# A change to a kernel

A Trainium2 kernel in raw Bass. Each change is traced through the code before it is run; then its result is given, and at the end why.

## The inputs

From the reference program:

~~~python
D_MODEL = 1024
BATCH = 1
SEQ = 256
DEPTH = 2
GRID_W = 64
CTX_LEN = 256
N_MIXERS = 4
DIFF_MIXER = 0
NA_MIXER = 1
GQA_MIXER = 2
CONV_MIXER = 3
HEAD_DIM = 64
ATTN_SCALE = HEAD_DIM ** -0.5
DIFF_HEADS = D_MODEL // (2 * HEAD_DIM)
NA_HEADS = D_MODEL // HEAD_DIM
NA_WR = 8
NA_WC = 16
NA_QC = 16
NA_KC = NA_QC + NA_WC
GQA_Q_HEADS = D_MODEL // HEAD_DIM
GQA_KV_HEADS = 4
GQA_GROUP = GQA_Q_HEADS // GQA_KV_HEADS
ROPE_THETA = 10000.0
Q_BLOCK = 128
CONV_WIDTH = 3
N_EXPERTS = 16
N_GROUPS = 4
GROUP_SIZE = N_EXPERTS // N_GROUPS
GROUP_SCORE_TOPK = 2
TOPK_GROUPS = 1
TOP_K = 2
EXPERT_FF = 512
NORM_EPS = 1e-6
NEG_INF = -1e30
kernel_name = 'hybrid_interleaved_diffusion_trunk_shared_router_moe'
_drawn_inputs = setup_inputs
def setup_inputs(seed: int = 0) -> dict:
    key = jax.random.key(seed)
    keys = iter(jax.random.split(key, 64))
    def nrm(shape, scale):
        return jax.random.normal(next(keys), shape, jnp.float32) * scale
    def gain(shape):
        return 1.0 + nrm(shape, 0.02)
    n_a, n_b, n_c, n_d = (len(range(m, DEPTH, N_MIXERS)) for m in range(N_MIXERS))
    d = D_MODEL
    fan = d ** -0.5
    return {
        'x': nrm((BATCH, SEQ, d), 1.0),
        'c': nrm((BATCH, d), 1.0),
        'ctx': nrm((BATCH, CTX_LEN, d), 1.0),
        'c_ctx': nrm((d,), 1.0),
        'ada_w': nrm((DEPTH, d, 6 * d), 0.5 * fan),
        'ada_b': nrm((DEPTH, 6 * d), 0.02),
        'norm1_g': gain((DEPTH, d)),
        'norm2_g': gain((DEPTH, d)),
        'final_norm_g': gain((d,)),
        'diff_w_qkv': nrm((n_a, d, 3 * d), fan),
        'diff_w_o': nrm((n_a, d, d), fan),
        'diff_lambda_q1': nrm((n_a, HEAD_DIM), 0.1),
        'diff_lambda_k1': nrm((n_a, HEAD_DIM), 0.1),
        'diff_lambda_q2': nrm((n_a, HEAD_DIM), 0.1),
        'diff_lambda_k2': nrm((n_a, HEAD_DIM), 0.1),
        'diff_subln_g': gain((n_a, 2 * HEAD_DIM)),
        'na_w_qkv': nrm((n_b, d, 3 * d), fan),
        'na_w_o': nrm((n_b, d, d), fan),
        'na_rpb': nrm((n_b, NA_HEADS, 2 * NA_WR - 1, 2 * NA_WC - 1), 0.1),
        'gqa_w_qkv': nrm((n_c, d, (GQA_Q_HEADS + 2 * GQA_KV_HEADS) * HEAD_DIM), fan),
        'gqa_w_o': nrm((n_c, GQA_Q_HEADS * HEAD_DIM, d), fan),
        'gqa_q_norm_g': gain((n_c, HEAD_DIM)),
        'gqa_k_norm_g': gain((n_c, HEAD_DIM)),
        'conv_w_in': nrm((n_d, d, 3 * d), fan),
        'conv_w': nrm((n_d, CONV_WIDTH, d), CONV_WIDTH ** -0.5),
        'conv_w_out': nrm((n_d, d, d), fan),
        'router_w': nrm((d, N_EXPERTS), fan),
        'router_bias': nrm((N_EXPERTS,), 0.01),
        'moe_w_gate': nrm((DEPTH, N_EXPERTS, d, EXPERT_FF), fan),
        'moe_w_up': nrm((DEPTH, N_EXPERTS, d, EXPERT_FF), fan),
        'moe_w_down': nrm((DEPTH, N_EXPERTS, EXPERT_FF, d), EXPERT_FF ** -0.5),
    }
def setup_inputs(seed=0):
    import zlib
    import numpy as np
    out = dict(_drawn_inputs(seed))
    spreads = {}
    factors = {'final_norm_g': 9.164, 'diff_subln_g': 3.757, 'na_rpb': 25.848}
    for name, (base, spread) in spreads.items():
        noise = np.random.default_rng([zlib.crc32(name.encode()), seed]).standard_normal(out[name].shape)
        drawn = base * np.exp(spread * noise) if base else spread * noise
        out[name] = jnp.asarray(drawn.astype(out[name].dtype))
    for name, factor in factors.items():
        out[name] = (out[name] * factor).astype(out[name].dtype)
    return out
~~~

## The kernel

This version passes the check below. Parts that the changes do not touch are left out, as marked.

~~~python
import math
from contextlib import ExitStack
import numpy as np
import concourse.bass as bass
from concourse import mybir
F32 = mybir.dt.float32
F32R = mybir.dt.float32r
I32 = mybir.dt.int32
ALU = mybir.AluOpType
ACT = mybir.ActivationFunctionType
X_AXIS = mybir.AxisListType.X
P = 128
D = 1024
KC = D // P
SEQ = 256
CTX = 256
LAYERS = 2
TILES = (SEQ + CTX) // P
CTX_TILES = CTX // P
GRID_W = 64
GRID_H = SEQ // GRID_W
HD = 64
# ... lines 23 to 26 left out
NA_WR, NA_WC = 8, 16
RPB_H, RPB_W = 2 * NA_WR - 1, 2 * NA_WC - 1
ROPE_THETA = 10000.0
LAMBDA_INIT = 0.8 - 0.6 * math.exp(-0.3 * 0)
N_EXP, N_GRP = 16, 4
GRP = N_EXP // N_GRP
FF = 512
# ... lines 34 to 46 stand in the diff
for _name, _n in CONST_PARTS:
    CONST_AT[_name] = (_at, _at + _n)
    _at += _n
CONST_COLS = _at
VEC_ROWS = {"c_ctx": (0, 8), "c": (8, 16), "norm1": (16, 32), "norm2": (32, 48), "subln": (48, 49)}
N_VEC = 49
def constants():
    t = np.zeros((P, CONST_COLS), np.float32)
    def put(name, a):
        lo, hi = CONST_AT[name]
        t[:, lo:hi] = a
    p = np.arange(P)
    put("ident", np.eye(P))
    mirrored = p // GRID_W * GRID_W + GRID_W - 1 - p % GRID_W
    put("mirror", mirrored[:, None] == p[None, :])
# ... lines 62 to 68 stand in the diff
    put("token", p[:, None] + P * np.arange(TILES) + 1)
    put("dest", p[:, None] + P * np.arange(2 * TILES) + 1)
    tok = np.arange(SEQ)
    inv = (np.float32(ROPE_THETA) ** (-np.arange(HD // 4, dtype=np.float32) / np.float32(HD // 4))).astype(np.float32)
# ... lines 73 to 83 left out
def build_trunk(nc, x, c, ctx, c_ctx, ada_w, ada_b, norm1_g, norm2_g, final_norm_g, diff_w_qkv, diff_w_o,
# ... lines 85 to 87 left out
    with ExitStack() as stack:
        def sb(name, shape, dt=F32):
            return stack.enter_context(nc.sbuf_tensor(name, shape, dt))
        def sem(name):
            return stack.enter_context(nc.semaphore(name))
        with ExitStack() as shared:
            def part(name, shape):
                return shared.enter_context(nc.sbuf_tensor(name, shape, F32R))
# ... lines 96 to 106 left out
        with nc.sbuf_tensor("expert_sets", [P, 2, 3, KC * STRIP], F32) as expert_sets:
# ... lines 108 to 113 left out
        cst = sb("cst", [P, CONST_COLS])
        resid = sb("resid", [P, TILES, D])
        qT = sb("qT", [P, KC, TILES * P])
        kT = sb("kT", [P, KC, TILES * P])
# ... lines 118 to 125 left out
        lam = sb("lam", [P, 8])
        subln = sb("subln", [P, 1])
        stat = sb("stat", [P, 4, 4 * DIFF_HEADS])
        att = sb("att", [P, 4, 8])
# ... lines 130 to 138 stand in the diff
        lam_in = val[:, 3, 0:4 * HD].rearrange("p (a b) -> p a b", b=HD)
        NORM_AT = {"1 of 0": 0, "sub": TILES, "2 of 0": TILES + 1, "1 of 1": 2 * TILES + 1, "2 of 1": 3 * TILES + 1}
        def norm_step(name):
            return NORM_AT[name] + 1
        def squares(name):
# ... lines 144 to 162 stand in the diff
        mod_dram = [nc.dram_tensor(f"mod_rows_{l}", [96, P], F32) for l in range(LAYERS)]
        def const(name, n=None):
            lo, hi = CONST_AT[name]
            return cst[:, lo:hi]
        ident = const("ident")
# ... lines 168 to 175 left out
        s_set = sem("fills_done")
# ... lines 177 to 225 left out
        s_ch = [sem(f"choices_{l}") for l in range(LAYERS)]
        s_rk = [sem(f"ranks_{l}") for l in range(LAYERS)]
        s_oh = [sem(f"slot_marks_{l}") for l in range(LAYERS)]
# ... lines 229 to 253 stand in the diff
        QKV = [diff_w_qkv, na_w_qkv]
        WO = [diff_w_o, na_w_o]
        ADA, ADA_QKV, ADA_ATT, ATT_STEP = 12, 4, 16, 3
        qkv_jobs, strips, at = [], [], []
        slot_of_next = 0
        for l in range(LAYERS):
# ... lines 260 to 264 left out
            def add(kind, j, entry, slot=None):
# ... lines 266 to 270 left out
            def add_qkv(g, slot=None):
                last = max(n for n, (gg, _) in enumerate(jobs) if gg == g)
# ... lines 273 to 295 left out
        def before_in_slot(l, slot, j):
            return max((i for i in range(j) if strips[l][i][4] == slot), default=None)
        def expert_slot(l, w):
# ... lines 299 to 304 stand in the diff
        qkv_pos = []
        for l in range(LAYERS):
            gs = list(dict.fromkeys(g for g, _ in qkv_jobs[l]))
            qkv_pos.append([(gs.index(g), sum(gg == g for gg, _ in qkv_jobs[l][:n]), g not in
# ... lines 309 to 311 left out
        def split_wo(eng, l, j):
            st = at[l]["wo", j]
            for half in range(2):
                ks = slice(half * KC // 2, (half + 1) * KC // 2)
                if eng is nc.scalar:
                    wait_strip(eng, l, st)
                    eng.wait_ge(s_sc[l], len(units[l]))
                    eng.copy(wo_high[:, j, ks], strip(l, st)[:, ks]).then_inc(s_whi, 1)
                else:
                    eng.wait_ge(s_whi, HALF_STRIPS * l + 12 + 2 * j + half + 1)
                    eng.tensor_tensor(w_low[:, strips[l][st][4], ks], strip(l, st)[:, ks], wo_high[:, j, ks],
                                      ALU.subtract).then_inc(s_wlo, 1)
        def split_out(eng, l, m):
            t = TILES_OF[l][m]
            for half in range(2):
                ks, cols = slice(half * KC // 2, (half + 1) * KC // 2), slice(t * P, (t + 1) * P)
                if eng is nc.scalar:
                    eng.wait_ge(s_oc[l], 2 * m + half + 1)
# ... lines 330 to 367 left out
        STREAM_BANKS = [(0, 1, 2, 3), (2, 3, 6, 7)]
# ... lines 369 to 406 left out
        NT = [len(t) for t in TILES_OF]
# ... lines 408 to 410 left out
        block = stack.enter_context(nc.Block())
        @block.sync
        def _(sp):
# ... lines 414 to 422 left out
            def load_strip(l, j):
                src, g, _, _, slot = strips[l][j]
                last = before_in_slot(l, slot, j)
                if last is not None:
                    _, _, used, value, _ = strips[l][last]
                    sp.wait_ge(used, value)
                sp.dma_start(strip(l, j), src.rearrange("(k p) n -> p k n", p=P)[:, :, g * STRIP:(g + 1) * STRIP]) \
                    .then_inc(s_ld[l][slot], 16)
# ... lines 431 to 435 left out
            for i, v in enumerate((diff_lambda_q1, diff_lambda_k1, diff_lambda_q2, diff_lambda_k2)):
                sp.dma_start(lam_in[:, i, :], v.broadcast_to([P, HD])).then_inc(s_late, 16)
            sp.dma_start(rbias[:], router_bias.partition_broadcast(P)).then_inc(s_late, 16)
            sp.dma_start(rw[:], router_w.rearrange("(k p) e -> p k e", p=P)).then_inc(s_late, 16)
            def load_rows(l, targets):
                for dst, piece, s in targets:
                    src = bass.AP(mod_dram[l], (piece * KC * 2 + s) * P, [[0, P], [2 * P, KC], [1, P]])
                    sp.dma_start(dst.rearrange("p (k n) -> p k n", n=P), src).then_inc(s_rows, 16)
# ... lines 444 to 452 left out
                load_strip(0, j)
            def store_h(l, tiles):
                for n in tiles:
# ... lines 456 to 462 stand in the diff
                for w in ws:
                    _, _, used, value, _ = strips[l][before_in_slot(l, expert_slot(l, w), len(strips[l]))]
                    sp.wait_ge(used, value)
                    expert_weights(l, w, 0, 1)
            def load_experts(l):
                free = {0: [(s_we, 2 * NT[l])], 2: [(s_hst, 16 * NT[l]), (s_h2t, 2 * NT[l])], 1: [(s_lg, NT[l])]}
                for slot, waits in free.items():
                    w = [expert_slot(l, w) for w in range(3)].index(slot)
                    for used, value in waits:
                        sp.wait_ge(used[l], value)
                    sp.wait_ge(m_wl[l][w], 16)
                    expert_weights(l, w, 1, 0)
                for w in range(3):
                    sp.wait_ge(m_wl[l][w], 16)
                sp.wait_ge(m_wl[l][0], 32)
                sp.wait_ge(s_idx[l], 1)
# ... lines 479 to 496 stand in the diff
                    for k in range(2):
                        src = y_dram[l][k * TILES * P + m * P:k * TILES * P + (m + 1) * P, :]
                        sp.dma_start(val[:, 2 * (m % 2) + k], src).then_inc(s_yl[l][m % 2], 16)
# ... lines 500 to 503 left out
            first_expert(0, (0,))
            store_h(0, range(NT[0] - 1))
            first_expert(0, (1, 2))
# ... lines 507 to 514 stand in the diff
            for par in range(2):
                for h in range(NA_HEADS):
                    src = bass.AP(na_rpb.tensor, h * RPB_H * RPB_W + (NA_WR - 1 - 2 - par) * RPB_W + NA_WC - GRID_W,
                                  [[1, GRID_W], [RPB_W, 6], [1, GRID_W]])
                    sp.dma_start(bias[par * GRID_W:(par + 1) * GRID_W, h], src).then_inc(s_bias, 16)
# ... lines 520 to 528 left out
            _, n1 = load_experts(1)
# ... lines 530 to 533 left out
            sp.wait_ge(s_out, 16 * NT[1])
        @block.gpsimd
        def _(pool):
            def in_turn():
                pool.sem_inc(s_turn, 1)
            fills = [0]
            def fill(dst, value):
                fills[0] += 1
                pool.memset(dst, value).then_inc(s_set, 1)
                pool.wait_ge(s_set, fills[0])
            fill(cond[:], 0.0)
            fill(qT[HD:P], 0.0)
            fill(q_odd0[0:HD], 0.0)
            for l in range(LAYERS):
                pool.wait_ge(s_wm[l], 2 * NT[l])
# ... lines 549 to 600 stand in the diff
                    pool.wait_ge(s_small, 16 * VECTOR_LOADS)
                    pool.wait_ge(s_bias, 16 * 2 * NA_HEADS)
                    table = bias[:].rearrange("p h r c -> p (h r) c")
                    valid = const("valid").unsqueeze(1).to_broadcast([P, NA_HEADS * 6, GRID_W])
                    invalid = const("invalid").unsqueeze(1).to_broadcast([P, NA_HEADS * 6, GRID_W])
                    pool.tensor_tensor(table, table, valid, ALU.mult).then_inc(s_bias_done, 1)
                    pool.wait_ge(s_bias_done, 1)
                    pool.tensor_tensor(table, table, invalid, ALU.add).then_inc(s_bias_done, 1)
        @block.scalar
        def _(act):
            def square_rows(t, src, dst):
                act.activation(dst, src, ACT.Square, accum_out=stat[:, 0, t:t + 1]).then_inc(s_sq, 1)
            act.wait_ge(s_vec, 1)
            act.wait_ge(s_set, 1)
            for s in range(2):
                act.activation(cond[:, :, s], vec[:, 8 * s:8 * s + 8], ACT.Silu).then_inc(s_cond, 1)
            def copy_mod(a):
# ... lines 618 to 620 left out
                act.copy(mod_part(a), ps[:, mod_banks(a)[0]]).then_inc(s_adc, 1)
# ... lines 622 to 636 left out
            for l in range(LAYERS):
# ... lines 638 to 744 left out
                def turned_out(m):
# ... lines 746 to 748 left out
                    for hf in range(2):
                        act.wait_ge(s_ot[l], 2 * m + hf + 1)
                        dst = hT[:, 4 * hf:4 * hf + 4, t * P:(t + 1) * P]
                        src = ps[:, 4 + hf].rearrange("p (k t) -> p k t", t=P)
                        if l == 0:
                            act.activation(dst, src, ACT.Copy, scale=subln[:, 0:1]).then_inc(s_oc[l], 1)
                        else:
                            act.copy(dst, src).then_inc(s_oc[l], 1)
# ... lines 757 to 779 left out
                norm2(NT[l] - 1)
                turned_h(NT[l] - 1)
# ... lines 782 to 798 stand in the diff
                for m in range(2):
                    weigh_first(l, m)
# ... lines 801 to 810 left out
        def _(dve):
            steps = [0]
            def step(ins):
                steps[0] += 1
                ins.then_inc(s_v, 1)
                dve.wait_ge(s_v, steps[0])
# ... lines 817 to 820 left out
            tt, ts, stt = dve.tensor_tensor, dve.tensor_scalar, dve.scalar_tensor_tensor
# ... lines 822 to 865 left out
            for l in range(LAYERS):
# ... lines 867 to 1033 left out
                hi, lo = r3(3, nt * N_GRP, 2), r3(4, nt * N_GRP, 2)
# ... lines 1035 to 1060 left out
                step(tt(w4, rt[:, 8:10, 0:w], rt[:, 1, 0:w].unsqueeze(1).to_broadcast([P, 2, w]), ALU.mult))
                step(dve.tensor_reduce(wts[:, :, 0:nt], w4.rearrange("p i (a b) -> p i a b", b=N_EXP), X_AXIS, ALU.add))
                step(tt(rt[:, 6, 0:nt], wts[:, 0, 0:nt], wts[:, 1, 0:nt], ALU.add))
# ... lines 1064 to 1084 stand in the diff
                    step(tt(w4, rt[:, 2:4, 0:w], rt[:, 8 + k, 0:w].unsqueeze(1).to_broadcast([P, 2, w]), ALU.mult))
                    step(dve.tensor_reduce(rt[:, 13:15, nt * k:nt * (k + 1)],
                                           w4.rearrange("p i (a b) -> p i a b", b=N_EXP), X_AXIS, ALU.add))
                Q = 2 * nt
                slot = const("slot").unsqueeze(1).to_broadcast([P, Q, SLOTS])
                tt(oh_slot[:, 0:Q], slot, rt[:, 13, 0:Q].unsqueeze(2).to_broadcast([P, Q, SLOTS]), ALU.is_equal).then_inc(s_oh[l], 1)
                blk = const("block").unsqueeze(1).to_broadcast([P, Q, BLK_COLS])
                step(tt(oh_blk[:, 0, 0:Q], blk, rt[:, 14, 0:Q].unsqueeze(2).to_broadcast([P, Q, BLK_COLS]), ALU.is_equal))
# ... lines 1093 to 1122 stand in the diff
                for m in range(2):
                    add_experts(l, m)
                if l == 0:
                    for t in range(CTX_TILES):
                        norm1(1, t)
            dve.wait_ge(s_sq, squares("2 of 1") + 2 * NT[1] - 1)
# ... lines 1129 to 1132 left out
            for m, t in enumerate(TILES_OF[1]):
                stt(tokm[:, t], resid[:, t], stat[:, 3, t:t + 1], rows[:, 4], ALU.mult, ALU.mult).then_inc(s_fin, 1)
        @block.tensor
        def _(pe):
            def turn(dst, src, rows_n=P):
                return pe.transpose(dst, src, ident[0:rows_n, 0:rows_n])
# ... lines 1139 to 1141 left out
            turn(ps[:, 7, 0:N_VEC], vec_rows[0:N_VEC, :], N_VEC).then_inc(s_vec_t, 1)
            turn(ps[:, 7, P:P + 96], adab_rows[0:96, :], 96).then_inc(s_vec_t, 1)
# ... lines 1144 to 1146 left out
            def mod_products(a):
# ... lines 1148 to 1153 left out
                for k in range(KC):
                    q = 32 * (k % 4)
                    mm = pe.matmul(ps[q:q + 32, mod_banks(a)[0], :], cond[:, k, :], strip(0, at[0]["ada", a])[:, k, :],
# ... lines 1157 to 1169 left out
            for l in range(LAYERS):
# ... lines 1171 to 1349 left out
                def logits(m):
                    t = TILES_OF[l][m]
                    pe.wait_ge(s_h[l], m + 1)
                    for hf in range(2):
                        if m >= 1:
                            pe.wait_ge((s_h2A, s_h2D)[hf][l], m)
                        for k in range(4):
                            mm = turn(ps[:, 2 + hf, k * P:(k + 1) * P], tokm[:, t, (4 * hf + k) * P:(4 * hf + k + 1) * P])
# ... lines 1358 to 1363 left out
                    for k in range(KC):
                        mm = pe.matmul(ps[:, 6, m * N_EXP:(m + 1) * N_EXP], hT[:, k, t * P:(t + 1) * P], rw[:, k, :],
                                       start=(k == 0), stop=(k == KC - 1))
                    mm.then_inc(s_lg[l], 1)
# ... lines 1368 to 1376 left out
                pe.wait_ge(s_oc[l], 2 * NT[l])
                pe.wait_ge(s_ch[l], 1)
                nt = NT[l]
# ... lines 1380 to 1382 left out
                for j in range(nt):
                    later = both[:, j * N_EXP:(j + 1) * N_EXP].unsqueeze(1).to_broadcast([P, nt - j, N_EXP])
                    mm = pe.matmul(ps[:, 4, (j + 1) * N_EXP:w + N_EXP].rearrange("p (a b) -> p a b", b=N_EXP), ones, later,
                                   start=False, stop=(j == nt - 1))
                mm.then_inc(s_rk[l], 1)
                pe.wait_ge(s_oh[l], 2)
                for q in range(2 * nt):
                    for g in range(GROUPS):
                        mm = pe.matmul(ps[g * SLOTS:(g + 1) * SLOTS, 4, P:P + 2 * BLK_COLS].rearrange("p (i s) -> p i s", i=2),
# ... lines 1392 to 1441 stand in the diff
def kernel(**inputs):
    import concourse.bacc as bacc
    from concourse.bass_utils import run_bass_kernel_spmd
# ... lines 1445 to 1454 left out
~~~

## The check

Each version is built for the chip and then run in the instruction-level simulator with its race detector on. The run must end, and the outputs must be finite and agree with the reference within bounds. A version can fail by a data race, a semaphore race, a deadlock, NaN or inf, wrong values, a read of memory that it has not written, or a refusal by the build. The simulator fills memory that was never written with NaN and refuses most reads of bytes that still belong to an earlier tile.

## Change 1, to the kernel above

~~~diff
--- before.py
+++ after.py
@@ -34,13 +34,13 @@
 STRIP = 512
 NEG = 1e30
 NO_ROW = 100000
-SLOTS = 64
+SLOTS = 32
 GROUPS = P // SLOTS
 MAX_BLOCKS = N_EXP + (2 * (SEQ + CTX) - N_EXP) // SLOTS
-BLK_COLS = MAX_BLOCKS + 1
-LIMITS = 2 * (SEQ + CTX) // SLOTS // 2
+BLK_COLS = MAX_BLOCKS + 3
+ROUND = 1.5 * 2.0 ** 23
 TILES_OF = [list(range(TILES)), list(range(CTX_TILES, TILES))]
-CONST_PARTS = [("ident", P), ("mirror", P), ("before", P), ("slot", SLOTS), ("half", 1), ("limit", LIMITS), ("block", BLK_COLS), ("rev_expert", N_EXP),
+CONST_PARTS = [("ident", P), ("mirror", P), ("before", P), ("slot", SLOTS), ("half", 1), ("block", BLK_COLS), ("rev_expert", N_EXP),
                ("rev_group", N_GRP), ("token", TILES), ("dest", 2 * TILES), ("cos", 2 * 32), ("sin", 2 * 32),
                ("valid", GRID_W), ("invalid", GRID_W)]
 CONST_AT, _at = {}, 0
@@ -62,7 +62,6 @@
     put("before", p[:, None] < p[None, :])
     put("slot", np.broadcast_to(np.arange(SLOTS), (P, SLOTS)))
     put("half", (p // SLOTS)[:, None] - GROUPS)
-    put("limit", np.broadcast_to(SLOTS * np.arange(LIMITS), (P, LIMITS)))
     put("block", np.broadcast_to(np.arange(BLK_COLS), (P, BLK_COLS)))
     put("rev_expert", np.broadcast_to(N_EXP - np.arange(N_EXP), (P, N_EXP)))
     put("rev_group", np.broadcast_to(N_GRP - np.arange(N_GRP), (P, N_GRP)))
@@ -130,9 +129,9 @@
         zeros = cond[:, 0, 2:2 + N_EXP]
         wts = sb("wts", [P, 2, TILES])
         slot_idx = sb("slot_idx", [P, 2 * BLK_COLS], I32)
-        plan = sb("plan", [1, 1 + N_EXP], I32)
-        gather_idx = sb("gather_idx", [P, 1], I32)
-        scatter_idx = sb("scatter_idx", [P, 1], I32)
+        plan = sb("plan", [1, 2 + N_EXP], I32)
+        gather_idx = sb("gather_idx", [P, 2], I32)
+        scatter_idx = sb("scatter_idx", [P, 2], I32)
         ps = stack.enter_context(nc.psum_tensor("ps", [P, 8, 512], F32))
         vec_rows = val[:, 1, 0:P]
         adab_rows = val[:, 2, 0:P]
@@ -144,19 +143,20 @@
             return NORM_AT[name] + (name == "1 of 0")
         FG = FF // GROUPS
         DG = D // GROUPS
-        blk_in = qT[:, 0, :]
-        blk_inT = qT[:, 1, :].rearrange("p (k t) -> p k t", t=P)
+        blk_in = [qT[:, 0, b * DG:(b + 1) * DG] for b in range(2)]
+        blk_inT = qT[:, 1, 0:DG].rearrange("p (k s) -> p k s", s=SLOTS)
         blk_silu = qT[:, 2, 0:FG]
         blk_act = qT[:, 3, 0:FG]
-        blk_actT = qT[:, 4, 0:FG].rearrange("p (k t) -> p k t", t=P)
-        blk_out = kT[:, 0, :]
+        blk_actT = qT[:, 4, 0:FG].rearrange("p (k s) -> p k s", s=SLOTS)
+        blk_none = kT[:, 7, 0:DG]
+        blk_out = [kT[:, 0, b * DG:(b + 1) * DG] for b in range(2)]
         q_odd0 = bias[:].rearrange("p h r c -> p (h r c)")[:, 0:KC * TILES * P].rearrange("p (k t) -> p k t", k=KC)
         last_gate0 = [bias[:].rearrange("p h r c -> p (h r c)")[:, s * D:(s + 1) * D] for s in range(2)]
         oh_slot = kT[:, 2, :].rearrange("p (q s) -> p q s", s=SLOTS)
-        oh_blk = kT[:, 3:5, :].rearrange("p a b -> p (a b)").rearrange("p (i q s) -> p i q s", i=2, s=BLK_COLS)
-        above = kT[:, 4, :]
+        oh_blk = kT[:, 3:5, :].rearrange("p a b -> p (a b)")[:, 0:4 * TILES * BLK_COLS] \
+            .rearrange("p (i q s) -> p i q s", i=2, s=BLK_COLS)
         rt = kT[:, 5:7, :].rearrange("p a b -> p (a b)").rearrange("p (i w) -> p i w", w=TILES * N_EXP)
-        slot_tab = rt[:, 0, 0:2 * BLK_COLS]
+        slot_tab = rt[:, 0:2, :].rearrange("p i w -> p (i w)")[:, 0:2 * BLK_COLS]
         ones = kT[:, 1, 0:P]
         h_dram = [nc.dram_tensor(f"h_rows_{l}", [TILES * P, D], F32).ap() for l in range(LAYERS)]
         y_dram = [nc.dram_tensor(f"expert_rows_{l}", [2 * TILES * P, D], F32).ap() for l in range(LAYERS)]
@@ -229,25 +229,23 @@
         s_tab = [sem(f"slot_table_{l}") for l in range(LAYERS)]
         s_idx = [sem(f"plan_ready_{l}") for l in range(LAYERS)]
         m_wl = [[sem(f"expert_{w}_loaded_{l}") for w in ("gate", "up", "down")] for l in range(LAYERS)]
-        m_gt = [sem(f"block_gates_{l}") for l in range(LAYERS)]
-        m_up = [sem(f"block_ups_{l}") for l in range(LAYERS)]
+        m_gu = [sem(f"block_gates_ups_{l}") for l in range(LAYERS)]
         m_dn = [sem(f"block_downs_{l}") for l in range(LAYERS)]
         m_xt = [sem(f"block_in_turned_{l}") for l in range(LAYERS)]
-        m_xc = [sem(f"block_in_copied_{l}") for l in range(LAYERS)]
         m_si = [sem(f"block_silu_{l}") for l in range(LAYERS)]
         m_ac = [sem(f"block_act_{l}") for l in range(LAYERS)]
         m_at = [sem(f"block_act_turned_{l}") for l in range(LAYERS)]
-        m_ae = [sem(f"block_act_turned_copied_{l}") for l in range(LAYERS)]
         m_y = [sem(f"block_out_{l}") for l in range(LAYERS)]
         m_ix = [sem(f"block_indices_{l}") for l in range(LAYERS)]
-        m_ga = [sem(f"block_gathered_{l}") for l in range(LAYERS)]
-        m_sc = [sem(f"block_scattered_{l}") for l in range(LAYERS)]
+        m_ga = [[sem(f"block_gathered_{l}_{b}") for b in range(2)] for l in range(LAYERS)]
+        m_sc = [[sem(f"block_scattered_{l}_{b}") for b in range(2)] for l in range(LAYERS)]
         s_yl = [[sem(f"expert_rows_loaded_{l}_{b}") for b in range(2)] for l in range(LAYERS)]
         s_cb = [sem(f"combined_{l}") for l in range(LAYERS)]
         s_fg = sem("final_gain_loaded")
         s_fms, s_frt = sem("final_mean_squares"), sem("final_roots")
         s_turn = sem("pool_turns")
         s_turn_sp = sem("sp_turns")
+        s_turn_pe = sem("pe_turns")
         s_fin = sem("final_ready")
         s_out = sem("out_stored")
         s_ld = [[sem(f"strip_loaded_{l}_{s}") for s in range(3)] for l in range(LAYERS)]
@@ -299,6 +297,11 @@
             return (strips[l][-1][4] + 1 + w) % 3
         def expert_strip(l, w, which):
             return expert_sets[:, which, expert_slot(l, w), :].rearrange("p (k n) -> p k n", n=D if w == 2 else STRIP)
+        def gate_and_up(l, which, k, g):
+            lo, hi = sorted((expert_slot(l, 0), expert_slot(l, 1)))
+            return expert_sets[:, which, lo:hi + 1:hi - lo, k * STRIP + g * FG:k * STRIP + (g + 1) * FG]
+        def gate_first(l):
+            return expert_slot(l, 0) < expert_slot(l, 1)
         def wait_strip(eng, l, j):
             slot = strips[l][j][4]
             eng.wait_ge(s_ld[l][slot], 16 * sum(entry[4] == slot for entry in strips[l][:j + 1]))
@@ -456,7 +459,7 @@
                     sp.wait_ge(s_h[l], n + 1)
                     sp.dma_start(h_dram[l][n * P:(n + 1) * P, :], tokm[:, TILES_OF[l][n]]).then_inc(s_hst[l], 16)
             def expert_weights(l, w, e, which):
-                w_dram = (moe_w_gate, moe_w_up, moe_w_down)[w][l].rearrange("e (k p) n -> e p k n", p=P)
+                w_dram = (moe_w_gate, moe_w_up, moe_w_down)[w][l].rearrange("e (p k) n -> e p k n", p=P)
                 sp.dma_start(expert_strip(l, w, which), w_dram[bass.ds(e, 1)].rearrange("a p k n -> p (a k) n")) \
                     .then_inc(m_wl[l][w], 16)
             def first_expert(l, ws):
@@ -479,18 +482,20 @@
                 with sp.Fori(0, (N_EXP - 2) // 2) as i:
                     for which in (1, 0):
                         e = 2 * i + (3 - which)
-                        blocks = sp.value_load(plan[0:1, bass.ds(e - 1, 1)], min_val=0, max_val=MAX_BLOCKS)
-                        for w, used in enumerate((m_gt, m_up, m_dn)):
+                        blocks = sp.value_load(plan[0:1, bass.ds(e - 1, 1)], min_val=1, max_val=MAX_BLOCKS)
+                        for w, used in enumerate((m_gu, m_gu, m_dn)):
                             sp.wait_ge(m_wl[l][(w + 1) % 3], e * 16 + 16 * (w == 2))
                             sp.sem_inc(s_turn_sp, 1)
-                            sp.wait_ge(used[l], blocks + 1)
+                            sp.wait_ge(used[l], blocks + (w == 2))
                             expert_weights(l, w, e, which)
                 for w in range(3):
                     sp.wait_ge(m_wl[l][w], 16 * N_EXP)
-                return (sp.value_load(plan[0:1, N_EXP - 1:N_EXP], min_val=0, max_val=MAX_BLOCKS),
-                        sp.value_load(plan[0:1, N_EXP:], min_val=1, max_val=MAX_BLOCKS))
-            def load_expert_rows(l, n):
-                sp.wait_ge(m_sc[l], n * 16 + 32)
+                return (sp.value_load(plan[0:1, N_EXP - 1:N_EXP], min_val=1, max_val=MAX_BLOCKS),
+                        sp.value_load(plan[0:1, N_EXP + 1:], min_val=N_EXP // 2, max_val=(MAX_BLOCKS + 1) // 2))
+            def load_expert_rows(l, pairs):
+                for b in range(2):
+                    sp.wait_ge(m_sc[l][b], pairs * 16 + 16 + 16 * b)
+                    sp.sem_inc(s_turn_sp, 1)
                 for m, t in enumerate(TILES_OF[l]):
                     if m >= 2:
                         sp.wait_ge(s_cb[l], m - 1)
@@ -507,8 +512,8 @@
             store_h(0, range(NT[0] - 1, NT[0]))
             sp.wait_ge(s_modD, 32)
             ring_blocks, n0 = load_experts(0)
-            for j, used in enumerate((m_gt, m_up, m_dn)):
-                sp.wait_ge(used[0], ring_blocks + 1)
+            for j, used in enumerate((m_gu, m_gu, m_dn)):
+                sp.wait_ge(used[0], ring_blocks + (j == 2))
                 load_strip(1, j)
             load_expert_rows(0, n0)
             sp.wait_ge(s_cb[0], NT[0])
@@ -549,52 +554,71 @@
                 fill(ones, 1.0)
                 h_rows = h_dram[l][0:NT[l] * P].rearrange("n (g f) -> (n g) f", g=GROUPS)
                 made = y_dram[l].rearrange("n (g f) -> (n g) f", g=GROUPS)
-                pool.memset(blk_in, 0.0).then_inc(m_ix[l], 1)
+                pool.memset(qT[:, 0, :], 0.0).then_inc(m_ix[l], 1)
                 pool.wait_ge(m_ix[l], 1)
                 pool.wait_ge(s_idx[l], 1)
-                n = pool.value_load(plan[0:1, N_EXP:], min_val=1, max_val=MAX_BLOCKS)
+                pairs = pool.value_load(plan[0:1, N_EXP + 1:], min_val=N_EXP // 2, max_val=(MAX_BLOCKS + 1) // 2)
                 last_row, last_made = pool.to_reg(GROUPS * NT[l] * P - 1), pool.to_reg(GROUPS * 2 * TILES * P - 1)
-                pool.tensor_copy(gather_idx[:], slot_idx[:, 0:1]).then_inc(m_ix[l], 1)
+                def gather(b):
+                    pool.indirect_dma_start(blk_in[b], None, h_rows,
+                                            bass.IndirectOffsetOnAxis(ap=gather_idx[:, b:b + 1], axis=0),
+                                            bounds_check=last_row, oob_is_err=False).then_inc(m_ga[l][b], 16)
+                def scatter(b, src):
+                    pool.indirect_dma_start(made, bass.IndirectOffsetOnAxis(ap=scatter_idx[:, b:b + 1], axis=0), src, None,
+                                            bounds_check=last_made, oob_is_err=False).then_inc(m_sc[l][b], 16)
+                pool.tensor_copy(gather_idx[:], slot_idx[:, 0:2]).then_inc(m_ix[l], 1)
                 pool.wait_ge(m_ix[l], 2)
                 pool.wait_ge(s_hst[l], 16 * NT[l])
-                pool.indirect_dma_start(blk_in, None, h_rows, bass.IndirectOffsetOnAxis(ap=gather_idx[:], axis=0),
-                                        bounds_check=last_row, oob_is_err=False).then_inc(m_ga[l], 16)
-                pool.memset(blk_out, 0.0).then_inc(m_ix[l], 1)
+                for b in range(2):
+                    gather(b)
+                pool.memset(blk_none, 0.0).then_inc(m_ix[l], 1)
                 pool.wait_ge(m_ix[l], 3)
-                pool.tensor_copy(scatter_idx[:], slot_idx[:, BLK_COLS:BLK_COLS + 1]).then_inc(m_ix[l], 1)
-                pool.wait_ge(m_ix[l], 4)
-                pool.indirect_dma_start(made, bass.IndirectOffsetOnAxis(ap=scatter_idx[:], axis=0), blk_out, None,
-                                        bounds_check=last_made, oob_is_err=False).then_inc(m_sc[l], 16)
-                with pool.Fori(0, n) as i:
-                    pool.wait_ge(m_ga[l], i * 16 + 16)
-                    pool.wait_ge(m_xt[l], i + 1)
+                pool.tensor_copy(scatter_idx[:, 1:2], slot_idx[:, 2 * BLK_COLS - 1:2 * BLK_COLS]).then_inc(m_ix[l], 1)
+                pool.tensor_copy(scatter_idx[:, 0:1], slot_idx[:, 2 * BLK_COLS - 1:2 * BLK_COLS]).then_inc(m_ix[l], 1)
+                pool.wait_ge(m_ix[l], 5)
+                scatter(1, blk_none)
+                pool.wait_ge(m_sc[l][1], 16)
+                for b in range(2):
+                    scatter(b, blk_none)
+                for b in range(2):
+                    pool.wait_ge(m_xt[l], b + 1)
+                    pool.tensor_copy(gather_idx[:, b:b + 1], slot_idx[:, b + 2:b + 3]).then_inc(m_ix[l], 1)
+                    pool.wait_ge(m_ix[l], b + 6)
                     in_turn()
-                    pool.tensor_copy(gather_idx[:], slot_idx[:, bass.ds(i + 1, 1)]).then_inc(m_ix[l], 1)
-                    pool.wait_ge(m_ix[l], i * 2 + 5)
+                    gather(b)
+                with pool.Fori(1, pairs) as j:
+                    for b in range(2):
+                        pool.wait_ge(m_xt[l], 2 * j + b + 1)
+                        in_turn()
+                        pool.tensor_copy(gather_idx[:, b:b + 1], slot_idx[:, bass.ds(2 * j + b + 2, 1)]).then_inc(m_ix[l], 1)
+                        pool.wait_ge(m_ix[l], 4 * j + 2 * b + 4)
+                        in_turn()
+                        gather(b)
+                        pool.wait_ge(m_sc[l][b], j * 16 + 16 * b)
+                        in_turn()
+                        pool.tensor_copy(scatter_idx[:, b:b + 1], slot_idx[:, bass.ds(2 * j + b + BLK_COLS - 2, 1)]) \
+                            .then_inc(m_ix[l], 1)
+                        pool.wait_ge(m_ix[l], 4 * j + 2 * b + 5)
+                        in_turn()
+                        pool.wait_ge(m_y[l], 2 * j + b)
+                        in_turn()
+                        scatter(b, blk_out[b])
+                for b in range(2):
+                    pool.wait_ge(m_sc[l][b], pairs * 16 + 16 * b)
                     in_turn()
-                    pool.indirect_dma_start(blk_in, None, h_rows, bass.IndirectOffsetOnAxis(ap=gather_idx[:], axis=0),
-                                            bounds_check=last_row, oob_is_err=False).then_inc(m_ga[l], 16)
-                    pool.wait_ge(m_sc[l], i * 16 + 16)
+                    pool.tensor_copy(scatter_idx[:, b:b + 1], slot_idx[:, bass.ds(2 * pairs + b + BLK_COLS - 2, 1)]) \
+                        .then_inc(m_ix[l], 1)
+                    pool.wait_ge(m_ix[l], 4 * pairs + b + 4)
                     in_turn()
-                    pool.tensor_copy(scatter_idx[:], slot_idx[:, bass.ds(i + BLK_COLS, 1)]).then_inc(m_ix[l], 1)
-                    pool.wait_ge(m_ix[l], i * 2 + 6)
-                    pool.wait_ge(m_y[l], i + 1)
+                    pool.wait_ge(m_y[l], 2 * pairs + b)
                     in_turn()
-                    pool.indirect_dma_start(made, bass.IndirectOffsetOnAxis(ap=scatter_idx[:], axis=0), blk_out, None,
-                                            bounds_check=last_made, oob_is_err=False).then_inc(m_sc[l], 16)
-                pool.wait_ge(m_sc[l], n * 16 + 16)
-                in_turn()
-                pool.tensor_copy(scatter_idx[:], slot_idx[:, bass.ds(n + BLK_COLS, 1)]).then_inc(m_ix[l], 1)
-                pool.wait_ge(m_ix[l], n * 2 + 5)
-                pool.wait_ge(m_y[l], n + 1)
-                in_turn()
-                pool.indirect_dma_start(made, bass.IndirectOffsetOnAxis(ap=scatter_idx[:], axis=0), blk_out, None,
-                                        bounds_check=last_made, oob_is_err=False).then_inc(m_sc[l], 16)
+                    scatter(b, blk_out[b])
                 if l == 0:
-                    pool.wait_ge(m_dn[0], n + 1)
-                    pool.wait_ge(m_xt[0], n + 1)
-                    pool.wait_ge(m_xc[0], n + 1)
-                    pool.wait_ge(m_ga[0], n * 16 + 16)
+                    pool.wait_ge(m_dn[0], 2 * pairs + 1)
+                    pool.wait_ge(m_xt[0], 2 * pairs + 1)
+                    pool.wait_ge(m_at[0], 2 * pairs + 1)
+                    for b in range(2):
+                        pool.wait_ge(m_ga[0][b], pairs * 16 + 16)
                     in_turn()
                     fill(qT[0:HD, :, 0:CTX], 0.0)
                     fill(qT[HD:P, :, CTX:], 0.0)
@@ -782,17 +806,22 @@
                 act.wait_ge(s_lg[l], NT[l])
                 act.activation(rt[:, 0, 0:NT[l] * N_EXP], ps[:, 6, 0:NT[l] * N_EXP], ACT.Exp, scale=-1.0).then_inc(s_le[l], 1)
                 act.wait_ge(s_idx[l], 1)
-                n = act.value_load(plan[0:1, N_EXP:], min_val=1, max_val=MAX_BLOCKS)
-                def block_inT():
-                    act.copy(blk_inT, ps[:, 2].rearrange("p (k t) -> p k t", t=P)).then_inc(m_xc[l], 1)
-                act.wait_ge(m_xt[l], 1)
-                block_inT()
-                with act.Fori(0, n) as i:
-                    act.wait_ge(m_gt[l], i + 2)
-                    act.wait_ge(m_ac[l], i + 1)
-                    act.activation(blk_silu, ps[:, 0, 0:FG], ACT.Silu).then_inc(m_si[l], 1)
-                    act.wait_ge(m_xt[l], i + 2)
-                    block_inT()
+                pairs = act.value_load(plan[0:1, N_EXP + 1:], min_val=N_EXP // 2, max_val=(MAX_BLOCKS + 1) // 2)
+                def copy_block_out(b):
+                    act.copy(blk_out[b], ps[:, 5, 0:DG]).then_inc(m_y[l], 1)
+                gate = ps[:, 0, 0:FG] if gate_first(l) else ps[:, 0, FG:2 * FG]
+                with act.Fori(0, pairs) as j:
+                    act.activation(att[:, 0, 3:4], att[:, 0, 0:1], ACT.Silu)
+                    for b in range(2):
+                        act.wait_ge(m_gu[l], 2 * j + b + 1)
+                        act.wait_ge(m_ac[l], 2 * j + b + 1)
+                        act.activation(blk_silu, gate, ACT.Silu).then_inc(m_si[l], 1)
+                        act.wait_ge(m_dn[l], 2 * j + b + 1)
+                        act.wait_ge(m_sc[l][1 - b], 16 * j + 16)
+                        copy_block_out(1 - b)
+                act.wait_ge(m_dn[l], 2 * pairs + 1)
+                act.wait_ge(m_sc[l][1], 16 * pairs + 16)
+                copy_block_out(1)
                 if l == 0:
                     for half in range(2):
                         split_weights(act, 1, 0, half)
@@ -1064,21 +1093,19 @@
                 step(dve.reciprocal(rt[:, 7, 0:nt], rt[:, 6, 0:nt]))
                 step(tt(wts[:, :, 0:nt], wts[:, :, 0:nt], rt[:, 7, 0:nt].unsqueeze(1).to_broadcast([P, 2, nt]), ALU.mult))
                 dve.wait_ge(s_rk[l], 1)
-                limits = CONST_AT["limit"][0]
-                def count_limits(dst, src, first, op):
-                    last = NT[l] * P // SLOTS
-                    c, b = src.shape[-1], last - first
-                    lim = cst[:, limits + first:limits + last].unsqueeze(1).to_broadcast([P, c, b])
-                    tmp = above[:, 0:c * b].rearrange("p (a b) -> p a b", b=b)
-                    step(tt(tmp, src.unsqueeze(2).to_broadcast([P, c, b]), lim, op))
-                    step(dve.tensor_reduce(dst, tmp, X_AXIS, ALU.add))
+                def rounded(dst, src, off):
+                    step(ts(dst, src, 1.0 / SLOTS, off, ALU.mult, ALU.add))
+                    step(ts(dst, dst, ROUND, None, ALU.add))
                 total = ps[:, 4, w:w + N_EXP]
                 nb, cum, base = rt[:, 5, 0:N_EXP], rt[:, 6, 0:N_EXP], rt[:, 7, 0:N_EXP]
-                count_limits(nb, total, 0, ALU.is_gt)
+                off = (SLOTS - 1) / (2 * SLOTS)
+                rounded(nb, total, off)
+                step(ts(nb, nb, -ROUND, 1.0, ALU.add, ALU.max))
                 step(dve.tensor_tensor_scan(cum, nb, zeros, 0.0, ALU.add, ALU.add))
                 step(tt(base, cum, nb, ALU.subtract))
                 rank, full = ps[:, 4, 0:w], rt[:, 3, 0:w]
-                count_limits(full, rank, 1, ALU.is_ge)
+                rounded(full, rank, -off)
+                step(ts(full, full, -ROUND, None, ALU.add))
                 step(stt(rt[:, 2, 0:w], full, -float(SLOTS), rank, ALU.mult, ALU.add))
                 step(tt(r3(3), r3(3), base.unsqueeze(1).to_broadcast([P, nt, N_EXP]), ALU.add))
                 for k in range(2):
@@ -1093,30 +1120,39 @@
                 here = oh_blk[:, 0, 0:Q].rearrange("p (k m) s -> p k m s", m=nt)
                 rows_to = oh_blk[:, 1, 0:Q].rearrange("p (k m) s -> p k m s", m=nt)
                 dest = const("dest").rearrange("p (k m) -> p k m", m=TILES)[:, :, 0:nt]
-                step(dve.memset(oh_blk[:, 1, 0:Q, 0:1], 0.0))
-                step(tt(rows_to[:, :, :, 1:], here[:, :, :, :-1], dest.unsqueeze(3).to_broadcast([P, 2, nt, BLK_COLS - 1]),
-                        ALU.mult))
+                step(tt(rows_to, here, dest.unsqueeze(3).to_broadcast([P, 2, nt, BLK_COLS]), ALU.mult))
                 token = const("token")[:, 0:nt].unsqueeze(1).unsqueeze(3)
                 tt(here, here, token.to_broadcast([P, 2, nt, BLK_COLS]), ALU.mult).then_inc(s_oh[l], 1)
-                step(dve.tensor_copy(plan[:, 1:], cum[0:1]))
+                half_n = rt[0:1, 8, 0:1]
+                step(ts(half_n, cum[0:1, N_EXP - 1:], 0.5, 0.25, ALU.mult, ALU.add))
+                step(ts(half_n, half_n, ROUND, None, ALU.add))
+                step(ts(half_n, half_n, -ROUND, None, ALU.add))
+                step(dve.tensor_copy(plan[:, 1:1 + N_EXP], cum[0:1]))
+                step(dve.tensor_copy(plan[:, 1 + N_EXP:], half_n))
                 dve.wait_ge(s_tab[l], 1)
                 tab = ps[:, 4, P:P + 2 * BLK_COLS]
                 step(ts(slot_tab, tab, 0.0, float(NO_ROW), ALU.is_equal, ALU.mult))
                 step(ts(slot_tab, slot_tab, const("half"), None, ALU.add))
                 sync(stt(slot_idx[:], tab, float(GROUPS), slot_tab, ALU.mult, ALU.add), s_idx[l])
-                n = dve.value_load(plan[0:1, N_EXP:], min_val=1, max_val=MAX_BLOCKS)
+                pairs = dve.value_load(plan[0:1, N_EXP + 1:], min_val=N_EXP // 2, max_val=(MAX_BLOCKS + 1) // 2)
+                up = ps[:, 0, FG:2 * FG] if gate_first(l) else ps[:, 0, 0:FG]
+                def turn_block_in(b):
+                    dve.transpose(blk_inT, blk_in[b].rearrange("p (j k) -> p k j", k=KC)).then_inc(m_xt[l], 1)
                 dve.sem_inc(m_ac[l], 1)
-                dve.sem_inc(m_y[l], 1)
-                with dve.Fori(0, n) as i:
-                    dve.wait_ge(m_si[l], i + 1)
-                    dve.wait_ge(m_up[l], i + 2)
-                    dve.wait_ge(m_at[l], i + 1)
-                    tt(blk_act, ps[:, 1, 0:FG], blk_silu, ALU.mult).then_inc(m_ac[l], 1)
-                    dve.wait_ge(m_at[l], i + 2)
-                    dve.tensor_copy(blk_actT, ps[:, 4, 0:FG].rearrange("p (k t) -> p k t", t=P)).then_inc(m_ae[l], 1)
-                    dve.wait_ge(m_dn[l], i + 2)
-                    dve.wait_ge(m_sc[l], i * 16 + 32)
-                    dve.tensor_copy(blk_out, ps[:, 5]).then_inc(m_y[l], 1)
+                dve.sem_inc(m_at[l], 1)
+                dve.wait_ge(m_ga[l][0], 16)
+                turn_block_in(0)
+                with dve.Fori(0, pairs) as j:
+                    for b in range(2):
+                        dve.wait_ge(m_ga[l][1 - b], 16 * j + 16 + 16 * b)
+                        dve.wait_ge(m_gu[l], 2 * j + b + 1)
+                        turn_block_in(1 - b)
+                        dve.wait_ge(m_si[l], 2 * j + b + 1)
+                        dve.wait_ge(m_at[l], 2 * j + b + 1)
+                        tt(blk_act, up, blk_silu, ALU.mult).then_inc(m_ac[l], 1)
+                        dve.wait_ge(m_ac[l], 2 * j + b + 2)
+                        dve.wait_ge(m_dn[l], 2 * j + b + 1)
+                        dve.transpose(blk_actT, blk_act.rearrange("p (j k) -> p k j", k=FF // P)).then_inc(m_at[l], 1)
                 if l == 0:
                     for half in range(2):
                         split_weights(dve, 1, 0, half)
@@ -1392,50 +1428,60 @@
                                        oh_slot[:, q], oh_blk[:, :, q], start=(q == 0), stop=(q == 2 * nt - 1),
                                        skip_group_check=True)
                 mm.then_inc(s_tab[l], 1)
-                def turn_block(gathered):
-                    pe.wait_ge(m_ga[l], gathered)
-                    for k in range(DG // P):
-                        mm = turn(ps[:, 2, k * P:(k + 1) * P], blk_in[:, k * P:(k + 1) * P])
-                    mm.then_inc(m_xt[l], 1)
                 def block_products(bank, n_out, lhs_T, n_chunks, weights):
                     for k in range(n_chunks):
-                        g_in, c = k // (n_chunks // GROUPS), k % (n_chunks // GROUPS)
                         for g in range(GROUPS):
-                            mm = pe.matmul(ps[g * SLOTS:(g + 1) * SLOTS, bank, 0:n_out],
-                                           lhs_T[:, c, g_in * SLOTS:(g_in + 1) * SLOTS],
-                                           weights[:, k, g * n_out:(g + 1) * n_out],
+                            mm = pe.matmul(ps[g * SLOTS:(g + 1) * SLOTS, bank, 0:n_out], lhs_T[:, k, :], weights(k, g),
                                            start=(k == 0), stop=(k == n_chunks - 1), skip_group_check=True)
                     return mm
+                def gates_ups(i, which):
+                    pe.wait_ge(m_xt[l], i + 1)
+                    pe.wait_ge(m_ac[l], i + 1)
+                    block_products(0, 2 * FG, blk_inT, KC, lambda k, g: gate_and_up(l, which, k, g)).then_inc(m_gu[l], 1)
+                def downs(i, which):
+                    pe.wait_ge(m_at[l], i + 2)
+                    pe.wait_ge(m_y[l], i + 1)
+                    down = expert_strip(l, 2, which)
+                    block_products(5, DG, blk_actT, FF // P, lambda k, g: down[:, k, g * DG:(g + 1) * DG]).then_inc(m_dn[l], 1)
+                def loaded(ws, value):
+                    for w in ws:
+                        pe.wait_ge(m_wl[l][w], value)
                 pe.wait_ge(s_idx[l], 1)
-                n = pe.value_load(plan[0:1, N_EXP:], min_val=1, max_val=MAX_BLOCKS)
-                for count in (m_gt, m_up, m_dn, m_at):
-                    pe.sem_inc(count[l], 1)
-                turn_block(16)
-                def block_of(e, which, i):
-                    pe.wait_ge(m_xc[l], i + 1)
-                    pe.wait_ge(m_wl[l][0], e * 16 + 16)
-                    block_products(0, FG, blk_inT, KC, expert_strip(l, 0, which)).then_inc(m_gt[l], 1)
-                    pe.wait_ge(m_wl[l][1], e * 16 + 16)
-                    block_products(1, FG, blk_inT, KC, expert_strip(l, 1, which)).then_inc(m_up[l], 1)
-                    turn_block(i * 16 + 32)
-                    pe.wait_ge(m_ac[l], i + 2)
-                    for k in range(FG // P):
-                        mm = turn(ps[:, 4, k * P:(k + 1) * P], blk_act[:, k * P:(k + 1) * P])
-                    mm.then_inc(m_at[l], 1)
-                    pe.wait_ge(m_ae[l], i + 1)
-                    pe.wait_ge(m_wl[l][2], e * 16 + 16)
-                    pe.wait_ge(m_y[l], i + 1)
-                    block_products(5, DG, blk_actT, FF // P, expert_strip(l, 2, which)).then_inc(m_dn[l], 1)
-                with pe.Fori(0, N_EXP // 2) as pair:
+                pairs = pe.value_load(plan[0:1, N_EXP + 1:], min_val=N_EXP // 2, max_val=(MAX_BLOCKS + 1) // 2)
+                n = pe.value_load(plan[0:1, N_EXP:N_EXP + 1], min_val=N_EXP, max_val=MAX_BLOCKS)
+                end = pe.value_load(plan[0:1, 1:2], min_val=1, max_val=MAX_BLOCKS)
+                pe.sem_inc(m_dn[l], 1)
+                loaded((0, 1), 16)
+                gates_ups(0, 1)
+                with pe.If(1 < end):
+                    loaded((2,), 16)
+                    with pe.Fori(1, end) as i:
+                        gates_ups(i, 1)
+                        downs(i - 1, 1)
+                def expert(e, which):
+                    first = pe.value_load(plan[0:1, bass.ds(e, 1)], min_val=1, max_val=MAX_BLOCKS)
+                    end = pe.value_load(plan[0:1, bass.ds(e + 1, 1)], min_val=1, max_val=MAX_BLOCKS)
+                    loaded((0, 1), e * 16 + 16)
+                    gates_ups(first, which)
+                    loaded((2,), e * 16)
+                    downs(first - 1, 1 - which)
+                    with pe.If(first + 1 < end):
+                        loaded((2,), e * 16 + 16)
+                        pe.sem_inc(s_turn_pe, 1)
+                        with pe.Fori(first + 1, end) as i:
+                            gates_ups(i, which)
+                            downs(i - 1, which)
+                with pe.Fori(0, N_EXP // 2 - 1) as pair:
                     for odd in range(2):
-                        e = 2 * pair + odd
-                        first = pe.value_load(plan[0:1, bass.ds(e, 1)], min_val=0, max_val=MAX_BLOCKS)
-                        end = pe.value_load(plan[0:1, bass.ds(e + 1, 1)], min_val=0, max_val=MAX_BLOCKS)
-                        with pe.If(first < end):
-                            with pe.Fori(first, end) as i:
-                                block_of(e, 1 - odd, i)
-                pe.wait_ge(m_xc[l], n + 1)
-                pe.wait_ge(m_y[l], n + 1)
+                        expert(2 * pair + 1 + odd, odd)
+                expert(N_EXP - 1, 0)
+                loaded((2,), 16 * N_EXP)
+                downs(n - 1, 0)
+                for count in (m_gu, m_dn):
+                    pe.matmul(ps[0:SLOTS, 7, 0:SLOTS], ident[:, 0:SLOTS], ident[:, 0:SLOTS], start=True, stop=True) \
+                        .then_inc(count[l], 1)
+                pe.wait_ge(m_ac[l], 2 * pairs + 1)
+                pe.wait_ge(m_y[l], 2 * pairs + 1)
 _INS = ["x", "c", "ctx", "c_ctx", "ada_w", "ada_b", "norm1_g", "norm2_g", "final_norm_g", "diff_w_qkv", "diff_w_o",
         "diff_lambda_q1", "diff_lambda_k1", "diff_lambda_q2", "diff_lambda_k2", "diff_subln_g",
         "na_w_qkv", "na_w_o", "na_rpb", "router_w", "router_bias", "moe_w_gate", "moe_w_up", "moe_w_down"]
~~~

### Trace

1. The hunks in order.
- Constants: SLOTS 64→32, so GROUPS=4, MAX_BLOCKS=16+(1024-16)//32=47, BLK_COLS=50; "limit" goes, ROUND arrives.
- Tiles: `plan` [1,18], `gather_idx` and `scatter_idx` [P,2].
- Views: FG=128, DG=256; `blk_in`, `blk_out` are pairs of 256 columns; `blk_none` is in kT 7; `oh_blk` is cut to 4·4·50=800 of 1024; `slot_tab` takes 100 columns over rt rows 0-1.
- Semaphores: m_gt and m_up become m_gu; m_xc and m_ae go; m_ga and m_sc split by parity; s_turn_pe is new.
- SP: weights in "e (p k) n" order, new waits. Pool: pairs of gathers and scatters. ACT: silu and output copy. DVE: rounding plan, 32x32 transposes. PE: gates one block ahead of downs.

2. Sizes. rt has width TILES·N_EXP=64, so rows 0-1 give 128 columns and 100 fit. The table in bank 4 is P to P+100=228, beside w+16 ≤ 80 rank columns. With Q=8, `oh_slot` has 512/32=16 q rows, enough. `oh_blk` takes two rows of 512, kT 3:5, while rt is kT 5:7 and `blk_none` kT 7, so nothing overlaps there. SBUF shrinks at `limit` and `slot` (40 words a partition) and grows at `block`, `slot_idx`, `plan` and the two index tiles (57 words).

3. Is the rounding exact? nb = round(total/32 + 31/64): total=32 gives 1.484→1, 33 gives 1.516→2, 64 gives 2.484→2, 0 gives 0.484→0, then max 1. Adding ROUND=1.5·2^23 rounds to an integer since the ulp there is 1, provided the first step is fp32-stored before ROUND is added; it is a separate instruction. Values k/64 are exact. full = round(rank/32-31/64): 0→-0.484→0, 31→0.484→0, 32→0.516→1. Correct. Can nb sum exceed 47? Minimum one each: with totals T summing to 1024, sum ceil ≤ 16+(1024-16)/32=47.5, so 47; an empty expert costs 1 and removes no more than the bound allows (15 others: 15+(1024-15)//32=46, plus 1 = 47). Bound holds. For layer 1, 512 rows give less.

4. half_n = round(n/2+0.25): n=16→8.25→8; n=17→8.75→9. So pairs=ceil(n/2), max 24 = (47+1)//2. The writes of `half_n` in rt row 8 come after `rt[:, 8:10]` was last used for the k loop; the `step` waits order these. plan[0] is not written in the diff: reads are plan[e-1..] from SP.

5. plan indices: plan[1+e]=cum[e], so plan[e]=start of e and plan[e+1]=end. SP reads plan[e-1] with e=2i+(3-which): which=1→e=2, which=0→e=3, so plan[1]=end of expert 0, which is when expert 0's set is free. Last i=6 gives e=14, 15. plan[15]=end of expert 14, plan[16]=n, plan[17]=pairs. PE reads plan[1:2], plan[16], plan[17]. plan[0] is never read: expert's e starts at 1. Set: expert 0 uses which=1, expert 1 uses 0, expert 2 uses 1. `expert(2*pair+1+odd, odd)`: e=1→0, e=2→1; e=15→0. Matches.

6. Block columns. Slot idx column s holds block s for gathers. Formerly the destination columns were shifted by one; now column BLK_COLS+s. Scatter i uses column 2j+b+BLK_COLS-2 = BLK_COLS+(2(j-1)+b): j=1,b=0→block 0. Final: 2·pairs+b+48 → blocks 2pairs-2+b. Maximal: 48+1+48=97<100. Gathers reach 2j+b+2 ≤ 2·23+3=49, in range. The dummy uses column 99, block 49, never above n-1=46, hence tab 0 and out of bounds: 0·4 + NO_ROW + half, which is 100000+(g-4) > the bound. For a live entry, 4·(token)+g-4 = 4(token-1)+g. Right, as "token" is index+1 and half = p//32-4.

7. Block layout: partition p = g·32+s, row (token·4+g) of 256 columns, so blk_in[32g+s, f] = x[s, 256g+f]. DVE transpose works in 32x32 blocks: the input is viewed `(j k) -> k j`, k in 0..7, j in 0..31, so columns for fixed k are f=8j+k. Output blk_inT[32g+j, k, s] = x[s, 256g+8j+k]. Partition q=32g+j holds d=8q+k. The weights use "(p k)" with row p·8+k: match. For act: FF=512, FG=128, blk_act[32g+s, f], f=4j+k, d=128g+4j+k=4(32g+j)+k, weights "(p k)" with k=4: match. Output of a matmul M=32 at partitions 32g, columns 0:n_out: fine.

8. gate_and_up: two sets at slots lo, hi, each STRIP per k, columns g·128: shape [P,2,128] as the moving operand against `ps[..., 0, 0:256]`. The slice `lo:hi+1:hi-lo` selects lo and hi, step 1 or 2. The output is 2-D 256 and the input 3-D of 256 elements. Would the shape mismatch be refused? The table matmul beside it rearranges its output to "p (i s) -> p i s" for a 3-D rhs, which makes this a question; the Trainium skill does not say that shapes must agree, only that the operand is a set of step/count pairs. The printed lines cannot settle it, though the element counts agree. `first=start` clears the whole bank per quadrant only, and each g is its own quadrant; gate and up are in one matmul, so no clearing clash.

9. DVE transpose with 3-D operands: out blk_inT [P,8,32], in [P,8,32]. dve blocks run on 32-element free groups, so k-major grouping is right provided the builder streams the pattern flat. blk_actT is [P,4,32]. Both in SBUF, fp32.

10. PE trips. Prologue: gates_ups(0): m_xt≥1, m_ac≥1 (DVE's sem_inc gives 1). Then gates_ups(1): m_xt≥2, m_ac≥2, downs(0): m_at≥2, m_y≥1. DVE j=0,b=0: m_ga[1]≥16, m_gu≥1, turn_block_in(1)→m_xt 2, silu 1, m_at≥1 (sem_inc), tt→m_ac 2, wait m_ac≥2, m_dn≥1 (PE sem_inc), transpose→m_at 2. ACT j=0,b=0: m_gu≥1, m_ac≥1, silu; m_dn≥1, m_sc[1]≥16, copy_block_out(1)→m_y 1. This first copy reads bank 5 before any downs of this layer.

11. Is bank 5 written then? For l=0 and l=1, earlier attention and projection stages use banks; STREAM_BANKS includes (0,1,2,3),(2,3,6,7), and ACT's turned_out uses 4+hf, so bank 5 partially and fully: `ps[:, 4+hf].rearrange("p (k t)")` with hf=1 reads all 512 columns of bank 5. It is written, and `s_oc` is awaited by PE before planning. So dummy data is finite and goes to blk_out[1], then overwritten later by copy for block 1. Does a scatter use it? Scatter count: j=1,b=0 waits m_y≥2, scatter blk_out[0]; m_y=2 is block 0's copy (ACT b=1 copies blk_out[0] after m_dn≥2). Good. j=1,b=1 m_y≥3. Final b=1: m_y≥2pairs+1, from ACT's tail copy. Good.

12. WAR on blk_out: copy at (j,b) into 1-b waits m_sc[1-b]≥16j+16. For b=0 at j: writes blk_out[1] holding block 2j-1; m_sc[1]: first dummy 16, second dummy 32, block 1's scatter 48. At j=1: needs ≥32, dummies only, nothing reads blk_out[1] then. At j=2: 48, block 1 scattered. Good. For b=1, blk_out[0]: m_sc[0] dummy 16, block 0 → 32. j=0 needs 16; j=1 needs 32. Good. Tail: 16pairs+16 for parity 1 covers block 2pairs-3. Good.

13. Pool scatter waits: m_sc[b]≥16j+16b: j=1: b=0 16; b=1 32; satisfied. Final pairs·16+16b: after loop, m_sc[0]=16+16(pairs-1)=16pairs; b=1 one more. Exact. SP: pairs·16+16+16b matches totals. Index counts m_ix: 1 memset, 2 copy, 3 memset, 4-5 copies, 6, 7 for b; loop j=1: 4+0+4=8, 9, b=1: 10, 11. j=2: 12. Final 4pairs+4, +5: exact (after pairs-1 trips 7+4(pairs-1)=4pairs+3).

14. Gathers: m_ga[b]: first 16, then 32, ... total pairs+1. Gather b=0 second overwrites blk_in[0] after m_xt≥1, and gather_idx is rewritten after m_xt≥b+1, which follows m_ga[b] complete. In loop j: m_xt≥2j+b+1. DVE needs m_ga[1-b]≥16j+16+16b: b=0 parity 1 block 2j+1 → 16(j+1); b=1 parity 0 block 2j+2→16j+32. Right. Last: j=pairs-1 turns block 2pairs; m_xt totals 2pairs+1. Columns up to 2pairs+1≤49 are gathered.

15. Odd n. n=17, pairs=9: DVE and ACT run 18 blocks; PE supplies n gates. The last phantom: one extra matmul for each of m_gu and m_dn into bank 7. m_gu reaches n+1=18, m_dn 1+17+1=19=2pairs+1. DVE's wait in the last trip m_gu≥18, fine. When n is even the increments are extra: m_gu=n+1, m_dn=n+2, no wait needs them. But the phantom m_dn increment for odd n may come before its gates are consumed; harmless: bank 0 is not rewritten, blk_out goes out of bounds.

16. Does the phantom race? ACT at trip 2j+b=n: waits m_dn≥n+1, i.e. downs(n-1) completed; the dummy follows. Its silu/`tt` re-read bank 0 with PE working on bank 7 and 5. Fine. Copies of bank 5 run after m_dn; phantom downs do not exist. For even n, m_gu=n+1 early lets nobody run. For a semaphore race: can m_dn's wait at n+1 be met by the dummy instead of downs(n-1)? Matmuls complete in order, so no. Bank 7 for layer 1: is anything else reading it? Later use of bank 7 starts with PE's own writes, which follow on PE's queue, but a concurrent reader of bank 7 on ACT/DVE would be attention work long finished.

17. PE deadlock check at n: downs(n-1) waits m_at≥n+1, m_y≥n. For n=16: DVE trip 15 needs m_gu≥16, m_ga[0]≥16·7+32=144 (9 gathers), m_dn≥16 (1+15 from downs(14)), issued before gates? downs(14) follows gates_ups(15). Good. ACT trip 15 waits m_dn≥16 then copies: m_y 16. downs(15): m_y≥16. Good. End: m_ac≥33 for pairs 16? With n=16, pairs=8, m_ac=17=2·8+1, m_y=17. Good.

18. Bank hazards. Gates(i+1) write bank 0 while ACT silu or DVE `tt` reads? gates_ups(i) waits m_ac≥i+1, after tt of block i-1, which follows silu. ACT and DVE read bank 0 together? tt waits m_si. The next silu waits m_ac. Good. blk_silu WAR: silu(i) waits m_ac≥i+1. blk_act WAR: tt waits m_at≥i+1. blk_actT WAR: transpose i waits m_dn≥i+1, meaning downs(i-1) done (1+i). blk_inT WAR: turn(i+1) waits m_gu≥i+1. Bank 5: downs(i) waits m_y≥i+1; at i the copy of block i-1 is m_y=i+1. Good. 

19. Weight sets. SP waits m_gu≥blocks(end of e-2): gates of that expert done; m_dn≥blocks+1. m_wl wait: w=0 waits m_wl[1]≥16e, and so on, chaining. PE needs (2,) 16e for downs(first-1), expert e-1 loaded: 16e. Deadlock? SP loading e=2 gates waits m_gu≥end0 after m_wl[1]≥32, both initial. downs of expert 0 wait only set 2. In the order gate, up, down of e: down waits m_dn≥end(e-2)+1, reached by PE in expert(e-1), whose weights are already requested. No cycle. Multiple waits with exact counts: chained increments on m_wl[w]: e·16+16 waits, with the previous load waited through (w+1)%3.

20. New semaphore risks: DVE's and PE's initial sem_incs. `dve.sem_inc(m_at)` then transposes on the same engine; m_dn's PE sem_inc then matmul increments; sequencer inc comes after s_idx. No engine waits for SP's `s_turn_sp` extra inc; the waits around it give load ordering. The layer-1 prefetch waits m_gu≥ring_blocks+0 (n), m_dn≥n+1: gates done. For odd n m_gu n. Fine; and SP's load_strip(1, j), j 0 to 2, maps to the gate, up, down slots in order through `slot_of_next`.

21. ACT's `att[:,0,3:4]` from `att[:,0,0:1]` is a table warm-up with no semaphore. att is written in attention by earlier phases, and column 3 is rewritten every trip by ACT alone; a DVE user of att in layer 1 comes after many semaphores. Whether column 0 is initialised lies in omitted lines; [P,4,8] row 0 suggests attention statistics. Is ACT's write of column 3 ordered against DVE's earlier access? ACT has waited s_idx, which DVE signals after all earlier steps.

22. Removed waits: PE transposes went, so blk_in has only DVE as reader; `blk_inT` is written by DVE into qT 1, formerly used by attention, long past. Pool's memset of qT row 0 follows the s_wm wait. `above` aliased kT 4 and is gone. slot_tab rows 0-1 columns overlap rt rows 0 and 1, last read by earlier steps. blk_out, kT 0, is read at j=1 only after copy. The end-of-layer Pool fill waits m_dn 2pairs+1 (n even: n+1, downs(n-1) done), m_xt, m_at 2pairs+1, m_ga. Even, odd both reach it. blk_silu and blk_act are readable until m_at's last: covered.

23. Weighing. Every counter walked ends exactly on its waits, and the layouts of transpose and "(p k)" weights agree. The residual risks are the 3-D moving operand against a 2-D output, and the unseen first writer of att column 0. The riskiest new access is the gather into blk_in one pair ahead, closed by `pool.wait_ge(m_xt[l], 2 * j + b + 1)`. The forecast is that the version passes.

Verdict before the run: it passes the check (chance of passing: 73 in 100).

### Result

The version passed the check. It also gave the right result on a Trainium2 chip.

## Why change 1 passed

A near version failed with a data race:

~~~text
RaceCondition: Single-core race (core 0)
WRITE(qT) without proper synchronization with prior op READ(qT) which is PE instruction #3467, but this WRITE is only synchronized with PE instructions through #3465.
Prior Instruction I-6055 :  PE Matmult out=[dt.float32@ps_set+3584:[[4096, 32], [1, 32]]] in=[dt.float32@qT_set+2048:[[4096, 128], [1, 32]], dt.float32@qT_set+2048:[[4096, 128], [1, 32]]] start_tensor_calc=True stop_tensor_calc=True tile_size=(128, 32) tile_position=(0, 0)  update:S[block_downs_0]++1
Current Instruction I-686 :  PL Memset out=[dt.float32@qT_set:[[4096, 64], [512, 8], [1, 256]]] mode=Const constant=0  update:S[fills_done]++1
~~~

From that version to this one:

~~~diff
--- before.py
+++ after.py
@@ -1479,5 +1479,5 @@
                 downs(n - 1, 0)
                 for count in (m_gu, m_dn):
-                    pe.matmul(ps[0:SLOTS, 7, 0:SLOTS], blk_actT[:, 0, :], blk_actT[:, 0, :], start=True, stop=True) \
+                    pe.matmul(ps[0:SLOTS, 7, 0:SLOTS], ident[:, 0:SLOTS], ident[:, 0:SLOTS], start=True, stop=True) \
                         .then_inc(count[l], 1)
                 pe.wait_ge(m_ac[l], 2 * pairs + 1)
~~~

The easiest break is in PE's two closing matmuls, which add one increment each to `m_gu` and `m_dn` so that an odd block count still reaches `2 * pairs`. For layer 0, Pool refills `qT` after `pool.wait_ge(m_dn[0], 2 * pairs + 1)`. PE's `m_dn` starts at 1, and n blocks bring it to n+1. With odd n that wait needs the extra increment. With even n, 2·pairs+1 = n+1 is already met by `downs(n - 1)`, and nothing else Pool waits on covers the closing matmuls.

So those matmuls may not read bytes that Pool refills. The near version read `blk_actT[:, 0, :]`, which is the first 32 columns of `qT[:, 4, 0:FG]`. The message agrees: the read is at `qT_set+2048` (4·512), it updates `block_downs_0`, and the Memset of partitions 0-63, eight rows, columns 0-255 overlaps it in those partitions. Pool is synchronized through #3465, the read is #3467; #3465 is likely the last down matmul, so n was likely even.

Here the operands are `ident[:, 0:SLOTS]`, a slice of `cst`, which that fill does not write. The output stays in bank 7. The rule, that a write needs proper synchronization with the prior read, comes from the message; the counts come from the code.

The trace in hindsight. No step reached the deciding point, the operands of the two closing matmuls. Steps 15 and 22 had the counts (m_dn = n+2, and the fill's wait met at n+1 for even n), but did not ask what the uncovered matmuls read.

Step 16, "PE working on bank 7 and 5", is false: a phantom silu waits for the `m_gu` matmul, which follows `downs(n - 1)`, so only bank 7 remains. Step 20, "m_gu≥ring_blocks+0 (n), m_dn≥n+1", is false: `ring_blocks` is `plan[15]`, the end of expert 14, as step 5 had it; n is `plan[16]`. Step 23, "Every counter walked ends exactly on its waits", is false for even n: by step 15 `m_gu` ends at n+1 and `m_dn` at n+2, each one above its last wait, and that surplus is what leaves the closing matmuls uncovered. Step 6's "never above n-1=46" stands the wrong way round: block 49 is always above n-1, which is at most 46, and that is why its table entry is 0.

The pass settles step 8's shape doubt and step 9's streaming order. Steps 16 (bank 7) and 21 (`att`) rested on left-out lines.

To carry over. When a dummy instruction is added only to even out a semaphore count, work out for each parity which increment meets the later wait, and check that the dummy's operands lie outside whatever the waiter then overwrites.
